# A change to a kernel

A Trainium2 kernel in raw Bass. Each change is traced through the code before it is run; then its result is given, and at the end why.

## The inputs

From the reference program:

~~~python
D_MODEL = 2048
BATCH = 1
SEQ = 256
DEPTH = 1
CHUNK = 64
EPS = 1e-6
S5_GROUPS = 32
S5_GROUP_DIM = 16
S5_WIDTH = S5_GROUPS * S5_GROUP_DIM
S5_STATE = 64
S5_DT_MIN = 1e-3
S5_DT_MAX = 1e-1
HG_HEADS = 6
HG_DK = 128
HG_DV = 128
HG_KEY_WIDTH = HG_HEADS * HG_DK
HG_WIDTH = HG_HEADS * HG_DV
ML_HEADS = 4
ML_DH = 192
ML_WIDTH = ML_HEADS * ML_DH
ML_CONV = 4
MIX_WIDTH = S5_WIDTH + HG_WIDTH + ML_WIDTH
N_BRANCH = 3
FFN_DIM = 5632
FFN_CONV = 3
IN_WIDTHS = (S5_WIDTH,
             HG_KEY_WIDTH, HG_KEY_WIDTH,
             HG_WIDTH, HG_WIDTH,
             ML_WIDTH, ML_WIDTH, ML_WIDTH,
             ML_HEADS, ML_HEADS,
             N_BRANCH * D_MODEL)
IN_TOTAL = 12040
_first_inputs = first_inputs
_narrow_inputs = first_inputs
Q_BLOCK = 128
D_PLE = 256
POOL_WIDTH = D_MODEL // 2
POOL_WINDOWS = (2, 4, 8, 16)
POOL_GROUPS = len(POOL_WINDOWS)
POOL_GROUP_WIDTH = POOL_WIDTH // POOL_GROUPS
V_HEAD = 128
MLA_HEADS = (D_MODEL // 2) // V_HEAD
QK_NOPE = 128
def setup_inputs(seed=0):
    out = dict(first_inputs(seed))
    for name, value in second_inputs(seed + 1).items():
        if name != "x":
            out[name + "_2"] = value
    return out
def setup_inputs(seed=0):
    import zlib
    import numpy as np
    out = dict(_drawn_inputs(seed))
    spreads = {}
    factors = {'mix_norm_gain_2': 8.0,
     'pool_scale_2': 7.062,
     'q_lat_gain_2': 8.0,
     'kv_lat_gain_2': 8.0,
     'w_uq_2': 4.839,
     'w_ukv_2': 3.541,
     'q_norm_gain_2': 8.0,
     'k_norm_gain_2': 8.0,
     'ffn_norm_gain_2': 8.0,
     'expert_u_2': 2.759,
     'ple_norm_gain_2': 64.0,
     'p_2': 3.546,
     'w_ple_gate_2': 5.296,
     'w_ple_proj_2': 3.546}
    for name, (base, spread) in spreads.items():
        noise = np.random.default_rng([zlib.crc32(name.encode()), seed]).standard_normal(out[name].shape)
        drawn = base * np.exp(spread * noise) if base else spread * noise
        out[name] = __import__('jax').numpy.asarray(drawn.astype(out[name].dtype))
    for name, factor in factors.items():
        out[name] = (out[name] * factor).astype(out[name].dtype)
    return out
~~~

## The kernel

This version passes the check below. Parts that the changes do not touch are left out, as marked.

~~~python
from contextlib import ExitStack
import numpy as np
import concourse.bass as bass
from concourse import mybir
F32 = mybir.dt.float32
F32R = mybir.dt.float32r
I32 = mybir.dt.int32
U32 = mybir.dt.uint32
ALU = mybir.AluOpType
ACT = mybir.ActivationFunctionType
AX = mybir.AxisListType
P = 128
T = 256
D = 2048
KD = D // P
# ... lines 16 to 21 left out
MH, MD = 4, 192
FT = 44
# ... lines 24 to 26 left out
NK = 128
# ... lines 28 to 35 left out
PANELS = {}
# ... lines 37 to 42 left out
    PANELS[_name] = _n
# ... lines 44 to 61 left out
def is_split(n):
    return any(split and first <= n < end for first, end, split in RUNS)
# ... lines 64 to 91 left out
OUT = {}
# ... lines 93 to 95 left out
    OUT[_name] = _n
# ... lines 97 to 104 left out
class Count:
    def __init__(self, eng, sem):
        self.eng, self.sem, self.base, self.i, self.per, self.k = eng, sem, 0, None, 0, 0
    def value(self):
        return self.base + self.k if self.i is None else self.i * self.per + (self.base + self.k)
    def mark(self, ins):
        ins.then_inc(self.sem, 1)
        self.k += 1
    def link(self, ins):
        self.mark(ins)
        self.eng.wait_ge(self.sem, self.value())
    def enter(self, i, per):
        self.base, self.k, self.i, self.per = self.base + self.k, 0, i, per
    def leave(self, times):
        assert self.k == self.per, (self.k, self.per)
        self.base, self.k, self.i = self.base + times * self.per, 0, None
def two_blocks_kernel(nc, xT, stream, params, consts, mixc, pT, pos, outT):
    ctx = ExitStack()
    with ctx:
        def sem(name):
            return ctx.enter_context(nc.semaphore(name))
        def sb(name, shape, dt=F32):
            return ctx.enter_context(nc.sbuf_tensor(name, shape, dt))
        ring = sb("ring", [P, SLOTS, D])
# ... lines 129 to 136 left out
            pass
        whi, wlo = (sb(name, [P, D], F32R) for name in ("whi", "wlo"))
# ... lines 139 to 151 stand in the diff
            return arena1[0:parts, at:at + n]
        def area2(at, n, parts=P):
            assert at + n <= ARENA2, (at, n)
            return arena2[0:parts, at:at + n]
        def area3(at, n, parts=P):
            assert at + n <= ARENA2 + KD * T, (at, n)
            return arena3[0:parts, at:at + n]
# ... lines 159 to 168 left out
        z2, y2 = area2(0, 17 * T), area2(W1 - 4096, KD * T)
        def z2t(k, n=1):
            return z2[:, k * T:(k + n) * T]
# ... lines 172 to 178 left out
        ZU, ZQ, ZF, ZI, ZG, ZC, ZV, ZO, ZIF, ZGA, ZGB = 0, 4, 10, 16, 22, 28, 34, 40, 46, 47, 63
# ... lines 180 to 198 left out
        men = area(W1 + 5384, T)
        mden = area(W1 + 5640, T)
# ... lines 201 to 207 stand in the diff
        posi = area2(at2 + 14336 + 5 * T, T, 64).bitcast(I32)
        pb = [qn, kn, qrope]
# ... lines 210 to 214 left out
        A = area3(0, NK * T)
        q2 = area3(0, 16 * T)
# ... lines 217 to 227 left out
        etm = area3(SCR + 13312, 3 * T)
        gsum = area3(SCR + 14080, 16)
# ... lines 230 to 239 stand in the diff
        w_hi = sem("w_hi")
        w_lo_pool, w_lo_dve = sem("w_lo_pool"), sem("w_lo_dve")
        quarter_used = sem("quarter_used")
        x_hi = sem("x_hi")
        x_lo_pool, x_lo_dve = sem("x_lo_pool"), sem("x_lo_dve")
        tile_hi, tile_lo = sem("tile_hi"), sem("tile_lo")
        res_parked, res_back = sem("res_parked"), sem("res_back")
        panel_done = sem("panel_done")
        evac_done = sem("evac_done")
# ... lines 249 to 251 left out
        S = {k: sem(k) for k in (
# ... lines 253 to 255 left out
            "hg_sc", "hg_masked", "hg_vt", "hg_vtc", "hg_o", "hg_oc", "hg_sq", "hg_ss", "hg_ms", "hg_rt",
# ... lines 257 to 263 stand in the diff
            "pp_out", "pp_ev", "out_ready")}
        def quarters(a, g):
            return a[:, g * QUARTER:(g + 1) * QUARTER]
        def turn(i, per, v):
            return v if i is None else i * per + v
        def wait_landed(eng, n, half, i=None, per=0):
            eng.wait_ge(landed[2 * (n % SLOTS) + half], turn(i, 16 * per // SLOTS, 16 * (n // SLOTS + 1)))
        def high_parts(act, n, i=None, per=0):
            s, before = split_index(n), split_before(n)
            for g in range(4):
                if g % 2 == 0:
                    wait_landed(act, n, g // 2, i, per)
                if before is not None and g < 3:
                    act.wait_ge(quarter_used, turn(i, 3 * per, 3 * (s - 1) + g + 1))
                elif before is not None:
                    act.wait_ge(panel_done, turn(i, per, before + 1))
                act.activation(quarters(whi, g), quarters(ring[:, n % SLOTS, :], g), ACT.Copy).then_inc(w_hi, 1)
        def rests(eng, n, i=None, per=0):
            first, done = (0, w_lo_pool) if eng is nc.gpsimd else (1, w_lo_dve)
            for g in (first, first + 2):
                eng.wait_ge(w_hi, turn(i, 4 * per, 4 * split_index(n) + g + 1))
                eng.tensor_tensor(quarters(wlo, g), quarters(ring[:, n % SLOTS, :], g), quarters(whi, g).bitcast(F32),
                                  ALU.subtract).then_inc(done, 1)
        def rests_loop(eng, n, count):
            turns = count // 4 if count >= 8 else 0
            if turns:
                with eng.Fori(0, turns) as i:
                    for j in range(4):
                        rests(eng, n + j, i, 4)
            for j in range(4 * turns, count):
# ... lines 294 to 304 stand in the diff
        def _(sp):
            def fill(n, half=None, i=None):
# ... lines 307 to 310 left out
            def refill(n, split, i=None):
                if not split:
                    sp.wait_ge(panel_done, turn(i, 2, n - 1))
# ... lines 314 to 326 left out
            for first, end, split in RUNS:
                first, end = first + SLOTS, min(end + SLOTS, NPANELS)
                turns = (end - first) // 2 if end - first >= 4 else 0
# ... lines 330 to 335 left out
            for q in range(4):
                sp.wait_ge(S["out_ready"], 4 * q + 4)
                sp.dma_start(outT[:, q * 4 * T:(q + 1) * 4 * T], res[:, q * 4 * T:(q + 1) * 4 * T]).then_inc(out_st, 16)
            sp.wait_ge(out_st, 64)
            sp.wait_ge(res_parked, 16)
        @block.tensor
        def _(pe):
            def arrive(n, i=None, per=0):
                for half in range(2):
                    wait_landed(pe, n, half, i, per)
            def slot(n, k, m=P, rows=slice(0, P)):
                return ring[rows, n % SLOTS, k * P:k * P + m]
            def project(n, p, src, i=None, pern=0, perp=0, norm=None):
                arrive(n, i, pern)
                if i is not None:
                    pe.wait_ge(evac_done, i * perp + (p - 3))
                elif p >= 4:
                    pe.wait_ge(evac_done, p - 3)
# ... lines 354 to 357 left out
                                   start=(k == 0), stop=(k == KD - 1))
# ... lines 359 to 369 stand in the diff
                    quarter_ready(n, g, i, 4)
# ... lines 371 to 378 stand in the diff
                    project_split(n, p, name)
                done = 1 if name else 0
                turns = (count - done) // 4
# ... lines 382 to 386 left out
            def project_loop(n, p, count, src, first=None):
                done = 4 if p == 0 else 0
                turns = (count - done) // 4
# ... lines 390 to 398 left out
            def square_quarter(r, sq, tiles, q, bank=4, i=None):
                pe.wait_ge(rms_sq, turn(i, 1, 4 * r + q + 1))
# ... lines 401 to 420 left out
            def accumulate_all(n, count, tiles_before):
                def one(k, i=None, first=False, end=False):
                    pe.wait_ge(tile_lo, turn(i, 4, tiles_before + k + 1))
# ... lines 424 to 430 stand in the diff
                turns = (count - 2) // 4
                with pe.Fori(0, turns) as i:
# ... lines 433 to 440 left out
            pe.wait_ge(panel_done, PANELS["s5"])
            pe.sem_inc(panel_done, 1)
            def s5_inputs(g):
                pe.wait_ge(evac_done, g + 1)
# ... lines 445 to 500 left out
            def hg_output(h):
# ... lines 502 to 504 left out
                pe.matmul(ps[:, 5, P:T], hvt[:, 0:P], hms[:, T:T + P], start=False, stop=True,
                          skip_group_check=True).then_inc(S["hg_o"], 1)
# ... lines 507 to 516 left out
            for h in range(HG):
                mm = pe.matmul(ps[:, 4 + h // 2, (h % 2) * T:(h % 2 + 1) * T], ones, zt(ZF + h), start=True, stop=True,
                               skip_group_check=True)
# ... lines 520 to 523 left out
            for c in range(2 * MH):
                h, half = c % MH, c // MH
# ... lines 526 to 694 left out
            def at_scores(h):
# ... lines 696 to 700 left out
                for b in range(2):
                    out = bank[:, b * P:b * P + P + b * P]
                    pe.matmul(out, q[:, b * P:(b + 1) * P], k[:, 0:P + b * P], start=True, stop=False, skip_group_check=True)
                    mm = pe.matmul(out, qq[0:64, b * P:(b + 1) * P], kk[0:64, 0:P + b * P], start=False, stop=True,
                                   skip_group_check=True)
                mm.then_inc(S["at_s"], 1)
            def at_values(h):
# ... lines 708 to 718 left out
                pe.matmul(ps[:, 7, P:T], vtm[:, 1024 + h * P:1024 + (h + 1) * P], pt[u][:, T:3 * P], start=False, stop=True,
                          skip_group_check=True).then_inc(S["at_o"], 1)
# ... lines 721 to 783 left out
        def _(dve):
            step = Count(dve, dve_step)
            evac = Count(dve, evac_done)
            L = step.link
            N = {}
            def tell(name, ins):
                if name not in N:
                    N[name] = Count(dve, S[name])
                N[name].link(ins)
            def tt(out, a, b, op):
                return dve.tensor_tensor(out, a, b, op)
            def ts(out, a, s1, s2, op0, op1=None):
                return dve.tensor_scalar(out, a, s1, s2, op0) if op1 is None else dve.tensor_scalar(out, a, s1, s2, op0, op1)
            def stt(out, a, s, b, op0, op1):
                return dve.scalar_tensor_tensor(out, a, s, b, op0, op1)
            rms_c = {k: Count(dve, s) for k, s in (("ms", rms_ms), ("out", rms_out))}
            def normalise(r, src, dst, gain, tiles, bank=4):
# ... lines 801 to 804 left out
                for k in range(tiles):
                    c = slice(k * T, (k + 1) * T)
                    last = stt(dst[:, c], src[:, c], pc(gain, k), rstd[:], ALU.mult, ALU.mult)
# ... lines 808 to 817 left out
            def add_residual(p, count):
                for j in range(4):
# ... lines 820 to 834 stand in the diff
            dve.wait_ge(x_in, 16)
# ... lines 836 to 858 left out
            for half in range(2):
                wait_landed(dve, n, half)
# ... lines 861 to 966 left out
            for k in range(6):
# ... lines 968 to 970 left out
                for d in range(1, 4):
                    last = stt(w[:, d:T], x[:, 0:T - d], pc("conv_w", (3 - d) * 6 + k), w[:, d:T], ALU.mult, ALU.add)
# ... lines 973 to 1023 left out
            def merge(m, i=None):
                v = (lambda c, per: c if i is None else i * per + c)
                gate = (lambda k: zt(k + m) if i is None else z[:, bass.ds(i * (4 * T) + (k + m) * T, T)])
                out = merged[:, m * T:(m + 1) * T] if i is None else merged[:, bass.ds(i * (4 * T) + m * T, T)]
                a, b = ps[:, 4 + 2 * (m % 2), 0:T], ps[:, 4 + 2 * (m % 2), T:2 * T]
                dve.wait_ge(panel_done, v(PANELS["merge"] + 2 * m + 2, 8))
                L(tt(mg[0], a, gate(ZGA), ALU.mult))
                L(tt(mg[1], b, gate(ZGB), ALU.mult))
                dve.wait_ge(evac_done, v(OUT["gc"] + m + 1, 4))
# ... lines 1033 to 1048 left out
            dve.wait_ge(evac_done, OUT["wout"])
            evac.base = OUT["wout"]
            add_residual(OUT["wout"], KD)
# ... lines 1052 to 1076 stand in the diff
                for b in range(8):
                    c = slice(b * BANK, (b + 1) * BANK)
                    tell("res_done", tt(res[:, c], src[:, c], ps[:, b, :], ALU.add))
            tile_c = Count(dve, tile_lo)
            def tile_rest(k, src, before, i=None):
                dve.wait_ge(tile_hi, turn(i, 4, before + k + 1))
                c = src[:, k * T:(k + 1) * T] if i is None else src[:, bass.ds(i * (4 * T) + k * T, T)]
                tile_c.mark(tt(tlo[k % 2], c, thi[k % 2].bitcast(F32), ALU.subtract))
            def accumulation_rests(n, count, src, before):
                tile_rest(0, src, before)
                turns = (count - 1) // 4
# ... lines 1088 to 1098 left out
            add_all(PANELS["down"] + FT, res)
            normalise(2, res, res, "final", KD, 0)
# ... lines 1101 to 1108 stand in the diff
                s3 = src[:, a * T:8 * T].rearrange("p (c t) -> p c t", t=T)
# ... lines 1110 to 1126 stand in the diff
                else:
                    dve.wait_ge(panel_done, PANELS["pool"] + 1)
# ... lines 1129 to 1131 left out
            ang, turns, cos, sin, kro = rope
# ... lines 1133 to 1141 left out
            for o in range(16):
                dve.wait_ge(S["at_q"], o + 1)
                bank = ps[:, 4 + o % 4, 0:T]
# ... lines 1145 to 1193 left out
            dve.wait_ge(evac_done, OUT["wout2"])
            evac.base, evac.k = OUT["wout2"], 0
            add_residual(OUT["wout2"], KD)
# ... lines 1197 to 1216 stand in the diff
                    top16(val[:, 16 * k:16 * k + 16], vidx[:, 16 * k:16 * k + 16], s12[:, k * NK:(k + 1) * NK])
                v4 = val[:, 256 * b:256 * b + 256].rearrange("p (h s k) -> p h s k", s=2, k=16)
                cb4 = cand[:, 2048 * b:2048 * b + 2048].rearrange("p (h i j) -> p h i j", i=16, j=16)
                L(tt(cb4, v4[:, :, 0, :].unsqueeze(3).to_broadcast([P, PH, 16, 16]),
# ... lines 1221 to 1229 stand in the diff
            L(dve.tensor_copy(gsum.unsqueeze(2), top))
            tell("pk_g", tt(c3, c3, gsum.unsqueeze(2).to_broadcast([P, 16, 16]), ALU.subtract))
# ... lines 1232 to 1235 left out
            L(dve.tensor_copy(vidf, vidx))
            e3 = eqt.rearrange("p (a j) -> p a j", j=16)
# ... lines 1238 to 1244 stand in the diff
                    i4 = vidf[:, 256 * b:256 * b + 256].rearrange("p (h s k) -> p h s k", s=2, k=16)[:, :, half, :]
                    L(tt(e4, e4, i4.unsqueeze(2).to_broadcast([P, PH, 16, 16]), ALU.mult))
                    L(dve.tensor_reduce(etm[:, half * T + b * P:half * T + (b + 1) * P], e3, AX.X, ALU.add))
            dve.wait_ge(S["pk_e"], 1)
            L(dve.tensor_reduce(gsum, c3, AX.X, ALU.add))
# ... lines 1250 to 1262 stand in the diff
                if g:
                    dve.wait_ge(S["tok_mm"], 4 * g if i is None else i * 16 + 4 * g)
                for t in range(4 * g, 4 * g + 4):
                    e = (lambda k: et[:, k * T + t:k * T + t + 1] if i is None else et[:, bass.ds(i * 16 + (k * T + t), 1)])
                    N["oh1_done"].mark(ts(oh1[:, t % 4 * P:(t % 4 + 1) * P], iota, e(0), e(2), ALU.is_equal, ALU.mult))
# ... lines 1268 to 1274 stand in the diff
                weigh(g)
            with dve.Fori(0, T // 16 - 1) as i:
# ... lines 1277 to 1288 left out
            def projected(half):
                dve.wait_ge(panel_done, PANELS["pp"] + half + 1)
                for b in range(4 * half, 4 * half + 4):
                    tell("pp_ev", dve.tensor_copy(ppj[:, b * BANK:(b + 1) * BANK], ps[:, b, :]))
            projected(0)
            normalise(7, res, nx(), "ple", KD)
            x_rest(dve, "ple", nx(), 1)
            rests(dve, PANELS["pg"])
            dve.wait_ge(panel_done, PANELS["pg"])
# ... lines 1298 to 1319 stand in the diff
            evac = Count(act, evac_done)
            sq_c, rt_c = Count(act, rms_sq), Count(act, rms_rt)
            N = {}
            def tell(name, ins):
                if name not in N:
                    N[name] = Count(act, S[name])
                N[name].link(ins)
            def fn(out, x, f, **kw):
                return act.activation(out, x, f, **kw)
# ... lines 1329 to 1337 left out
            def high_and_squares(n, p):
                with act.Fori(0, 4) as i:
# ... lines 1340 to 1342 left out
                    act.wait_ge(evac_done, i * 4 + (p + 4))
                    c = bass.ds(i * (4 * T), 4 * T)
                    sq_c.link(fn(nx()[:, c], res[:, c], ACT.Square))
                    sq_c.leave(4)
            def x_high_norm(r, name):
                for q in range(4):
                    act.wait_ge(rms_out, 4 * r + q + 1)
                    x_high(act, name, q, nx())
            def accumulation_high(n, count, src, before):
                def tile(k, i=None):
                    act.wait_ge(panel_done, turn(i, 4, n + k - 1))
                    c = src[:, k * T:(k + 1) * T] if i is None else src[:, bass.ds(i * (4 * T) + k * T, T)]
                    fn(thi[k % 2], c, ACT.Copy).then_inc(tile_hi, 1)
                tile(0)
                turns = (count - 1) // 4
                with act.Fori(0, turns) as i:
                    for k in range(1, 5):
                        tile(k, i)
                        high_parts(act, n + k, i, 4)
# ... lines 1362 to 1381 stand in the diff
            act.wait_ge(par_in, 16)
# ... lines 1383 to 1399 left out
            for m in range(4):
                if m < 3:
                    act.wait_ge(S["s5_glu"], m + 1)
                else:
                    act.wait_ge(panel_done, PANELS["glu"] + 1)
# ... lines 1405 to 1441 left out
            for c in range(2 * MH):
                h, half = c % MH, c // MH
                act.wait_ge(S["ml_qk"], c + 1)
                for mi, (tile, r0, rows, _) in enumerate(head_parts(h)):
                    x = ps[r0:r0 + rows, 4 + c % 4, mi * T:(mi + 1) * T]
                    dst = (mca[:, tile * T:(tile + 1) * T] if half else zt(ZC + tile))[r0:r0 + rows, :]
# ... lines 1448 to 1475 left out
            def gate(m, i=None):
                act.wait_ge(panel_done, PANELS["merge"] + 2 * m + 1 if i is None else i * 8 + (PANELS["merge"] + 2 * m + 1))
                if m >= 2:
                    act.wait_ge(S["branch_read"], m - 1 if i is None else i * 4 + (m - 1))
                evac.link(fn(mg[3 + m % 2], ps[:, (OUT["gc"] + m) % 4, 0:T], ACT.Sigmoid))
# ... lines 1481 to 1489 left out
            act.wait_ge(panel_done, PANELS["merge"] + 31)
# ... lines 1491 to 1497 left out
            with act.Fori(0, FT // 2) as i:
                N["ff_silu"].enter(i, 2)
# ... lines 1500 to 1506 stand in the diff
            accumulation_high(PANELS["down"], FT, gff, 0)
            high_parts(act, PANELS["in2"])
            squares(res, nx(), KD, lambda q: act.wait_ge(S["res_done"], 2 * q + 2))
            root(2)
# ... lines 1511 to 1518 stand in the diff
            ang, _, cos, sin, _ = rope
# ... lines 1520 to 1524 left out
            def take(o):
                act.wait_ge(S["at_q"], o + 1)
                bank = ps[:, 4 + o % 4, :]
# ... lines 1528 to 1566 left out
            x_high(act, "y", 3, y2)
# ... lines 1568 to 1576 stand in the diff
                else:
                    act.wait_ge(panel_done, PANELS["subk"] + 1)
# ... lines 1579 to 1590 stand in the diff
            experts(24, 40)
            act.wait_ge(S["pk_tc"], 1)
            experts(64, 64)
            N["oh2_act"], N["oh2_sq"] = Count(act, S["oh2_act"]), Count(act, S["oh2_sq"])
            def two(g, i=None):
                for t in range(2):
                    c = T + 4 * g + 2 + t
                    e = et[:, c:c + 1] if i is None else et[:, bass.ds(i * 8 + c, 1)]
                    ins = fn(osq[:, t * P:(t + 1) * P], iota, ACT.Square, bias=e, scale=-1.0)
                    N["oh2_sq"].mark(ins) if t == 0 else N["oh2_sq"].link(ins)
                if g >= 2:
                    act.wait_ge(S["tok_mm"], turn(i, 8, 4 * g - 4))
# ... lines 1603 to 1615 left out
            squares(res, nx(), KD, lambda q: act.wait_ge(S["res_done"], 2 * q + 10))
# ... lines 1617 to 1636 stand in the diff
        def _(pool):
# ... lines 1638 to 1659 left out
            pool.dma_start(outT, res[:]).then_inc(res_parked, 16)
            rests_loop(pool, PANELS["pq"] + 1, KD - 1)
            rests_loop(pool, PANELS["eu"], NK + 1)
            pool.wait_ge(panel_done, PANELS["ev"])
            pool.wait_ge(res_parked, 16)
# ... lines 1665 to 1697 left out
def _pack(blocks):
# ... lines 1699 to 1701 left out
    for i in range(n):
        part = a[:, i * D:(i + 1) * D]
# ... lines 1704 to 1743 left out
        for half in range(2):
# ... lines 1745 to 1778 left out
    for name, src in (("mix", "mix_norm"), ("ffn", "ffn_norm"), ("final", "final_norm"), ("mix2", "mix_norm_gain_2"),
                      ("ffn2", "ffn_norm_gain_2"), ("ple", "ple_norm_gain_2"), ("s5_d", "s5_d"), ("b_glu", "s5_b_glu"),
                      ("hg_lb", "hg_lower_bounds"), ("hg_norm", "hg_norm"), ("conv_b", "ml_conv_b"), ("ml_norm", "ml_norm"),
                      ("pool_scale", "pool_scale_2"), ("q_lat", "q_lat_gain_2"), ("kv_lat", "kv_lat_gain_2")):
# ... lines 1783 to 1792 left out
    for name, src in (("qn", "q_norm_gain_2"), ("kn", "k_norm_gain_2")):
# ... lines 1794 to 1835 left out
~~~

## The check

Each version is built for the chip and then run in the instruction-level simulator with its race detector on. The run must end, and the outputs must be finite and agree with the reference within bounds. A version can fail by a data race, a semaphore race, a deadlock, NaN or inf, wrong values, a read of memory that it has not written, or a refusal by the build. The simulator fills memory that was never written with NaN and refuses most reads of bytes that still belong to an earlier tile. The race detector takes semaphore waits and drains, with what follows from them, as order. Queue order serves between TensorE's matmuls and transposes, except in the row-tile case below; on another engine it does not order a compute instruction's write after an earlier compute instruction's read, whatever the distance. It also counts as data races, when nothing orders them, two engines on one PSUM bank and 32-partition quadrant, reads included; two matmuls from different row tiles of one tiling mode into one bank and quadrant; and two Pool instructions in which different Q7 cores both read or both write the same 16 partitions, the cores being counted from each operand's start partition. A wait on an engine's compute instruction covers its earlier compute instructions. Most reads of SBUF or PSUM bytes last written under another tensor's name are refused, padding included.

## Change 1, to the kernel above

~~~diff
--- before.py
+++ after.py
@@ -139,13 +139,13 @@
         with nc.sbuf_tensor("parked", [P, 8192], F32) as parked:
             res2 = parked[:, 2 * T:2 * T + KD * T]
             pTs = parked[:, 28 * T:30 * T]
-        xhi, xlo = (sb(name, [P, KD * T], F32R) for name in ("xhi", "xlo"))
+        xhl = sb("xhl", [P, KD, 2, T], F32R)
         with nc.sbuf_tensor("arena3", [P, ARENA2 + KD * T], F32) as arena3:
             pass
         arena2 = sb("arena2", [P, ARENA2])
         res = sb("res", [P, KD * T])
-        thi = [xhi[:, k * T:(k + 1) * T] for k in range(2)]
-        tlo = [xlo[:, (14 + k) * T:(15 + k) * T] for k in range(2)]
+        pair = [xhl[:, k, :, :] for k in (0, KD - 1)]
+        thi, tlo = ([a[:, part, :] for a in pair] for part in range(2))
         ps = ctx.enter_context(nc.psum_tensor("ps", [P, 8, BANK], F32))
         def area(at, n, parts=P):
             assert at + n <= ARENA1, (at, n)
@@ -201,7 +201,7 @@
         merged = area(24 * T, KD * T)
         mg = [area(W1 + k * T, T) for k in range(6)]
         gff = area2(0, FT * T)
-        fa, fb = area2(FT * T, T), area2(FT * T + T, T)
+        fa, fb, fx = (area2((FT + k) * T, T) for k in range(3))
         at2 = 17 * T
         qn, kn, qrope, krope, rq, sq, vtm = (area2(at2 + k * 2048, 2048) for k in range(7))
         rope = [area2(at2 + 14336 + k * T, T, 64) for k in range(5)]
@@ -230,10 +230,12 @@
         TAIL = NK * T
         et = area3(TAIL, 3 * T)
         oh1 = area3(TAIL + 768, 4 * P)
+        ex = [area3(TAIL + 768 + k * T, T) for k in range(2)]
         oh2 = area3(TAIL + 1280, 8 * P)
         osq = area3(TAIL + 2304, 2 * P)
         ppj = area3(0, KD * T)
         gt = area3(4096, 4 * T)
+        gx = [area3(4096 + (4 + k) * T, T) for k in range(2)]
         x_in, par_in, con_in, mix_in, pos_in, p_in, out_st = (sem(s) for s in (
             "x_in", "par_in", "con_in", "mix_in", "pos_in", "p_in", "out_st"))
         landed = [sem(f"landed{s}") for s in range(2 * SLOTS)]
@@ -257,7 +259,7 @@
             "yb_done", "ml_conv", "ml_ca", "ml_qk", "ml_qkc", "ml_ax", "ml_e", "ml_e1", "ml_ln", "ml_rows",
             "ml_at", "ml_atc", "ml_vt", "ml_vtc", "ml_bc", "ml_x", "ml_w", "ml_sc", "ml_p", "ml_nd", "ml_h",
             "ml_sq", "ml_ss", "ml_ms", "ml_rt", "ml_og", "yc_done", "sig_ab", "branch_read", "merged_done",
-            "ff_silu", "ff_out", "res_done",
+            "ff_silu", "ff_out", "ff_conv", "res_done", "ex_act", "gate_act",
             "po_d", "po_y", "po_yc", "rp_angle", "rp_sin", "at_q", "at_qc", "at_sq", "at_ss", "at_ms", "at_rt",
             "at_qn", "at_rot", "at_rotc", "at_done", "at_s", "at_mx", "at_e", "at_p", "at_t", "at_tc", "at_o", "at_oc",
             "pk_s", "pk_sc", "pk_g", "pk_e", "pk_et", "pk_t", "pk_tc", "oh1_done", "oh2_done", "oh2_turn", "oh2_act", "oh2_sq", "tok_mm", "tok_ev",
@@ -294,11 +296,13 @@
                 rests(eng, n + j)
         def x_high(act, name, q, src, i=None):
             c = slice(4 * q * T, 4 * (q + 1) * T) if i is None else bass.ds(i * (4 * T), 4 * T)
-            act.activation(xhi[:, c], src[:, c], ACT.Copy).then_inc(x_hi, 1)
+            k = slice(4 * q, 4 * (q + 1)) if i is None else bass.ds(i * 4, 4)
+            act.activation(xhl[:, k, 0, :], src[:, c].rearrange("p (k t) -> p k t", t=T), ACT.Copy).then_inc(x_hi, 1)
         def x_rest(eng, name, src, q):
-            c = slice(4 * q * T, 4 * (q + 1) * T)
+            k = slice(4 * q, 4 * (q + 1))
+            x = src[:, 4 * q * T:4 * (q + 1) * T].rearrange("p (k t) -> p k t", t=T)
             eng.wait_ge(x_hi, XQ[name] + q + 1)
-            eng.tensor_tensor(xlo[:, c], src[:, c], xhi[:, c].bitcast(F32), ALU.subtract) \
+            eng.tensor_tensor(xhl[:, k, 1, :], x, xhl[:, k, 0, :].bitcast(F32), ALU.subtract) \
                 .then_inc(x_lo_dve if q % 2 else x_lo_pool, 1)
         block = ctx.enter_context(nc.Block())
         @block.sync
@@ -359,11 +363,17 @@
                 mm.then_inc(panel_done, 1)
             def quarter_ready(n, g, i=None, per=0):
                 pe.wait_ge((w_lo_pool, w_lo_dve)[g % 2], turn(i, 2 * per, 2 * split_index(n) + g // 2 + 1))
-            def products(out, k, hi, lo, start, stop, **kw):
+            def products(out, k, hl, start, stop, **kw):
                 b = slice(k * P, (k + 1) * P)
-                pe.matmul(out, whi[:, b], hi, start=start, stop=False, **kw)
-                pe.matmul(out, whi[:, b], lo, start=False, stop=False, **kw)
-                return pe.matmul(out, wlo[:, b], hi, start=False, stop=stop, **kw)
+                pe.matmul(out, whi[:, b], hl[:, 0, :], start=start, stop=False, **kw)
+                pe.matmul(out, whi[:, b], hl[:, 1, :], start=False, stop=False, **kw)
+                return pe.matmul(out, wlo[:, b], hl[:, 0, :], start=False, stop=stop, **kw)
+            def wide_products(bank, k):
+                b = slice(k * P, (k + 1) * P)
+                pe.matmul(ps[:, bank, :], whi[:, b], xhl[:, k, :, :].rearrange("p a t -> p (a t)"), start=(k == 0), stop=False,
+                          skip_group_check=True)
+                return pe.matmul(ps[:, bank, T:2 * T], wlo[:, b], xhl[:, k, 0, :], start=False, stop=(k == KD - 1),
+                                 skip_group_check=True)
             def project_split(n, p, name, i=None):
                 pe.wait_ge(evac_done, turn(i, 4, p - 3))
                 for g in range(4):
@@ -371,8 +381,7 @@
                     if name:
                         pe.wait_ge((x_lo_pool, x_lo_dve)[g % 2], XQ[name] // 2 + g // 2 + 1)
                     for k in range(4 * g, 4 * g + 4):
-                        t = slice(k * T, (k + 1) * T)
-                        mm = products(ps[:, p % 4, 0:T], k, xhi[:, t], xlo[:, t], k == 0, k == KD - 1)
+                        mm = wide_products(p % 4, k)
                     mm.then_inc(quarter_used if g < 3 else panel_done, 1)
             def split_loop(n, p, count, name=None):
                 if name:
@@ -424,7 +433,7 @@
                     for g in range(4):
                         quarter_ready(n + k, g, i, 4)
                         for m in range(4 * g, 4 * g + 4):
-                            mm = products(ps[:, m // 2, (m % 2) * T:(m % 2 + 1) * T], m, thi[k % 2], tlo[k % 2],
+                            mm = products(ps[:, m // 2, (m % 2) * T:(m % 2 + 1) * T], m, pair[k % 2],
                                           first and m % 2 == 0, end, skip_group_check=True)
                         mm.then_inc(quarter_used if g < 3 else panel_done, 1)
                 one(0, first=True)
@@ -820,15 +829,34 @@
                     evac_add(p + j, j)
                 with dve.Fori(0, count // 4 - 1) as i:
                     evac.enter(i, 4)
+                    step.enter(i, 4)
                     for j in range(4, 8):
                         evac_add(p + j, j, i)
                     evac.leave(count // 4 - 1)
+                    step.leave(count // 4 - 1)
             def evac_add(p, j, i=None):
                 n = panel_of(p)
                 rests(dve, n + 1, i, 4)
                 dve.wait_ge(panel_done, turn(i, 4, n + 1))
                 c = res[:, j * T:(j + 1) * T] if i is None else res[:, bass.ds(i * (4 * T) + j * T, T)]
-                evac.link(tt(c, c, ps[:, p % 4, 0:T], ALU.add))
+                L(tt(c, c, ps[:, p % 4, 0:T], ALU.add))
+                evac.link(tt(c, c, ps[:, p % 4, T:2 * T], ALU.add))
+            def join(out, p):
+                evac.link(dve.tensor_reduce(out, ps[:, p % 4, :].rearrange("p (a t) -> p t a", a=2), AX.X, ALU.add))
+            def rests_and_outputs(n, p, count, dst, last=None):
+                turns = (count - 1) // 4
+                with dve.Fori(0, turns) as i:
+                    evac.enter(i, 4)
+                    for j in range(4):
+                        rests(dve, n + j + 1, i, 4)
+                        dve.wait_ge(panel_done, turn(i, 4, n + j + 1))
+                        join(dst[:, bass.ds(i * (4 * T) + j * T, T)], p + j)
+                    evac.leave(turns)
+                for j in range(4 * turns, count):
+                    if j < count - 1 or last:
+                        rests(dve, n + j + 1)
+                    dve.wait_ge(panel_done, n + j + 1)
+                    join(dst[:, j * T:(j + 1) * T], p + j)
             def panel_of(p):
                 return p - OUT["wout"] + PANELS["wout"] if p < OUT["up"] else p - OUT["wout2"] + PANELS["wout2"]
             dve.wait_ge(par_in, 16)
@@ -1052,25 +1080,29 @@
             normalise(1, res, nx(), "ffn", KD)
             for q in (1, 3):
                 x_rest(dve, "ffn", nx(), q)
-            N["ff_out"] = Count(dve, S["ff_out"])
+            N["ff_out"], N["ff_conv"] = Count(dve, S["ff_out"]), Count(dve, S["ff_conv"])
             def ffn_pair(u, i):
                 for half, f in ((0, fa), (1, fb)):
                     p = OUT["up"] + 2 * u + half
                     rests(dve, PANELS["up"] + 2 * u + half + 1, i, 4)
                     w = (lambda c: par[:, bass.ds(i * 16 + (COL["fconv"] + 8 * u + 4 * half + c), 1)])
-                    x = ps[:, p % 4, 0:T]
                     dve.wait_ge(panel_done, i * 4 + (PANELS["up"] + 2 * u + half + 1))
-                    L(ts(f, x, w(2), w(3), ALU.mult, ALU.add))
-                    L(stt(f[:, 1:T], x[:, 0:T - 1], w(1), f[:, 1:T], ALU.mult, ALU.add))
-                    evac.link(stt(f[:, 2:T], x[:, 0:T - 2], w(0), f[:, 2:T], ALU.mult, ALU.add))
+                    join(fx, p)
+                    L(ts(f, fx, w(2), w(3), ALU.mult, ALU.add))
+                    L(stt(f[:, 1:T], fx[:, 0:T - 1], w(1), f[:, 1:T], ALU.mult, ALU.add))
+                    last = stt(f[:, 2:T], fx[:, 0:T - 2], w(0), f[:, 2:T], ALU.mult, ALU.add)
+                    if half == 0:
+                        tell("ff_conv", last)
+                    else:
+                        L(last)
                 dve.wait_ge(S["ff_silu"], i * 2 + (u + 1))
                 tell("ff_out", tt(gff[:, bass.ds(i * (2 * T) + u * T, T)], fa, fb, ALU.mult))
             with dve.Fori(0, FT // 2) as i:
-                for c, per in ((step, 8), (evac, 4), (N["ff_out"], 2)):
+                for c, per in ((step, 10), (evac, 4), (N["ff_out"], 2), (N["ff_conv"], 2)):
                     c.enter(i, per)
                 for u in range(2):
                     ffn_pair(u, i)
-                for c in (step, evac, N["ff_out"]):
+                for c in (step, evac, N["ff_out"], N["ff_conv"]):
                     c.leave(FT // 2)
             def add_all(n, src):
                 dve.wait_ge(panel_done, n)
@@ -1101,8 +1133,14 @@
             normalise(3, res, nx(), "mix2", KD)
             for q in (1, 3):
                 x_rest(dve, "mix2", nx(), q)
-            rests_loop(dve, PANELS["in2"] + 1, 8)
-            dve.wait_ge(evac_done, OUT["in2"] + 8)
+            evac.base, evac.k = OUT["in2"], 0
+            def project2(j):
+                if j < 16:
+                    rests(dve, PANELS["in2"] + j + 1)
+                dve.wait_ge(panel_done, PANELS["in2"] + j + 1)
+                join(z2t(j), OUT["in2"] + j)
+            for j in range(8):
+                project2(j)
             src = z2
             for k in range(4):
                 dst, d, a = pb[k % 2], 1 << k, 2 * k
@@ -1110,17 +1148,18 @@
                 d3 = dst[:, a * T:8 * T].rearrange("p (c t) -> p c t", t=T)
                 L(tt(d3[:, :, d:T], s3[:, :, d:T], s3[:, :, 0:T - d], ALU.add))
                 L(dve.tensor_copy(d3[:, :, 0:d], s3[:, :, 0:d]))
-                rests(dve, PANELS["in2"] + 9 + 2 * k)
+                project2(8 + 2 * k)
                 c = slice(a * T, (a + 2) * T)
                 cnt = mc("invcnt", T, k * T).unsqueeze(1).to_broadcast([P, 2, T])
                 L(tt(pb[2][:, c].rearrange("p (c t) -> p c t", t=T), dst[:, c].rearrange("p (c t) -> p c t", t=T), cnt, ALU.mult))
-                rests(dve, PANELS["in2"] + 10 + 2 * k)
+                project2(9 + 2 * k)
                 last = tt(pb[2][:, c], pb[2][:, c], z2[:, c], ALU.subtract)
                 if k < 3:
                     L(last)
                 else:
                     tell("po_d", last)
                 src = dst
+            project2(16)
             for c in range(8):
                 if c < 7:
                     dve.wait_ge(S["po_y"], c + 1)
@@ -1197,20 +1236,37 @@
             normalise(6, res, nx(), "ffn2", KD)
             for q in (1, 3):
                 x_rest(dve, "ffn2", nx(), q)
-            rests_loop(dve, PANELS["pq"] + 1, 16 - 1)
-            rests(dve, PANELS["eu"])
+            evac.base, evac.k = OUT["pq"], 0
+            rests_and_outputs(PANELS["pq"], OUT["pq"], 16, q2, True)
+            def expert(e, i=None):
+                rests(dve, PANELS["eu"] + e + 1, i, 4)
+                if e:
+                    joined(e - 1, i)
+            def joined(e, i=None):
+                dve.wait_ge(panel_done, turn(i, 4, PANELS["eu"] + e + 1))
+                if e >= 2:
+                    dve.wait_ge(S["ex_act"], turn(i, 4, e - 1))
+                join(ex[e % 2], OUT["eu"] + e)
+            def expert_loop(e, count):
+                with dve.Fori(0, count // 4) as i:
+                    evac.enter(i, 4)
+                    for j in range(4):
+                        expert(e + j, i)
+                    evac.leave(count // 4)
+                for j in range(count // 4 * 4, count):
+                    expert(e + j)
             def top16(vals, idx, src):
                 L(dve.max(vals[:, 0:8], src))
                 L(dve.max_index(idx[:, 0:8], vals[:, 0:8], src))
                 L(dve.match_replace(src, vals[:, 0:8], src, -3e38))
                 L(dve.max(vals[:, 8:16], src))
                 L(dve.max_index(idx[:, 8:16], vals[:, 8:16], src))
-            eu = PANELS["eu"] + 1
+            eu = 0
             for b in range(2):
                 for c in range(16):
                     k = 16 * b + c
                     if c % 2:
-                        rests(dve, eu)
+                        expert(eu)
                         eu += 1
                     if c % 4 == 0:
                         dve.wait_ge(S["pk_sc"], 4 * b + c // 4 + 1)
@@ -1221,9 +1277,8 @@
                      v4[:, :, 1, :].unsqueeze(2).to_broadcast([P, PH, 16, 16]), ALU.add))
                 for h in range(PH):
                     k = PH * b + h
-                    if h % 2:
-                        rests(dve, eu)
-                        eu += 1
+                    expert(eu)
+                    eu += 1
                     top16(cval[:, 16 * k:16 * k + 16], cidx[:, 16 * k:16 * k + 16], cand[:, 256 * k:256 * k + 256])
             c3 = cval.rearrange("p (h k) -> p h k", k=16)
             top = cval.rearrange("p (h k) -> p h k", k=16)[:, :, 0:1]
@@ -1238,7 +1293,7 @@
             e4 = eqt.rearrange("p (h k j) -> p h k j", k=16, j=16)
             for half in range(2):
                 for b in range(2):
-                    rests(dve, eu)
+                    expert(eu)
                     eu += 1
                     L(tt(e3, cdf[half][:, P * b:P * b + P].unsqueeze(2).to_broadcast([P, P, 16]),
                          iota[:, 0:16].unsqueeze(1).to_broadcast([P, P, 16]), ALU.is_equal))
@@ -1250,13 +1305,14 @@
             L(dve.reciprocal(gsum, gsum))
             tell("pk_et", tt(etm[:, 2 * T:3 * T].rearrange("p (h k) -> p h k", k=16), c3,
                              gsum.unsqueeze(2).to_broadcast([P, 16, 16]), ALU.mult))
-            rests_loop(dve, eu, PANELS["eu"] + NK // 2 + 1 - eu)
+            expert_loop(eu, NK // 2 - eu)
             dve.wait_ge(S["pk_t"], 1)
             dve.wait_ge(res_parked, 16)
             for k in range(2):
                 L(dve.tensor_copy(et[:, k * T:(k + 1) * T], ps[:, 4 + k, 0:T]))
             tell("pk_tc", dve.tensor_copy(et[:, 2 * T:3 * T], ps[:, 6, 0:T]))
-            rests_loop(dve, PANELS["eu"] + NK // 2 + 1, NK // 2)
+            expert_loop(NK // 2, NK // 2)
+            joined(NK - 1)
             N["oh1_done"], N["tok_ev"] = Count(dve, S["oh1_done"]), Count(dve, S["tok_ev"])
             a3 = A.rearrange("p (e t) -> p t e", t=T)
             def rows(g, i=None):
@@ -1268,7 +1324,7 @@
             def weigh(g, i=None):
                 c = a3[:, 4 * g:4 * g + 4, :] if i is None else a3[:, bass.ds(i * 16 + 4 * g, 4), :]
                 N["tok_ev"].mark(tt(c, c, ps[:, 4 + g % 4, :].rearrange("p (t e) -> p t e", e=P), ALU.mult))
-            dve.wait_ge(evac_done, OUT["pg"])
+            dve.wait_ge(S["ex_act"], NK)
             rows(0)
             for g in range(3):
                 rows(g + 1)
@@ -1298,22 +1354,35 @@
             x_rest(dve, "ple", nx(), 3)
             projected(1)
             N["out_ready"] = Count(dve, S["out_ready"])
-            def finish(j, i=None):
+            evac.base, evac.k = OUT["pg"], 0
+            def gate(j, i=None):
                 if j < KD - 1:
                     rests(dve, PANELS["pg"] + j + 1, i, 4)
-                dve.wait_ge(evac_done, turn(i, 4, OUT["pg"] + j + 1))
+                dve.wait_ge(panel_done, turn(i, 4, PANELS["pg"] + j + 1))
+                if j >= 2:
+                    dve.wait_ge(S["gate_act"], turn(i, 4, j - 1))
+                join(gx[j % 2], OUT["pg"] + j)
+            def finish(j, i=None):
+                dve.wait_ge(S["gate_act"], turn(i, 4, j + 1))
                 c, r = (a[:, j * T:(j + 1) * T] if i is None else a[:, bass.ds(i * (4 * T) + j * T, T)] for a in (ppj, res))
                 L(tt(c, c, gt[:, j % 4 * T:(j % 4 + 1) * T], ALU.mult))
                 tell("out_ready", tt(r, r, c, ALU.add))
-            with dve.Fori(0, KD // 4 - 1) as i:
-                step.enter(i, 4)
-                N["out_ready"].enter(i, 4)
-                for j in range(4):
-                    finish(j, i)
-                step.leave(KD // 4 - 1)
-                N["out_ready"].leave(KD // 4 - 1)
+            gate(0)
+            for j in range(1, 4):
+                gate(j)
+                finish(j - 1)
+            with dve.Fori(0, KD // 4 - 2) as i:
+                for c in (step, evac, N["out_ready"]):
+                    c.enter(i, 4)
+                for j in range(4, 8):
+                    gate(j, i)
+                    finish(j - 1, i)
+                for c in (step, evac, N["out_ready"]):
+                    c.leave(KD // 4 - 2)
             for j in range(KD - 4, KD):
-                finish(j)
+                gate(j)
+                finish(j - 1)
+            finish(KD - 1)
         @block.scalar
         def _(act):
             step = Count(act, act_step)
@@ -1362,20 +1431,20 @@
                 for k in range(1 + 4 * turns, count):
                     tile(k)
                     high_parts(act, n + k)
+            def high_loop(n, count):
+                with act.Fori(0, count // 4) as i:
+                    for j in range(4):
+                        high_parts(act, n + j, i, 4)
             def read_outputs(n, p, count, dst, at):
-                turns = 0 if count < 8 else (count - 1) // 4 if is_split(n) else count // 4
+                turns = 0 if count < 8 else count // 4
                 if turns:
                     with act.Fori(0, turns) as i:
                         evac.enter(i, 4)
                         for j in range(4):
-                            if is_split(n):
-                                high_parts(act, n + j + 1, i, 4)
                             act.wait_ge(panel_done, i * 4 + (n + j + 1))
                             evac.link(fn(dst[:, bass.ds(i * (4 * T) + (at + j) * T, T)], ps[:, (p + j) % 4, 0:T], ACT.Copy))
                         evac.leave(turns)
                 for j in range(4 * turns, count):
-                    if is_split(n) and j < count - 1:
-                        high_parts(act, n + j + 1)
                     act.wait_ge(panel_done, n + j + 1)
                     evac.link(fn(dst[:, (at + j) * T:(at + j + 1) * T], ps[:, (p + j) % 4, 0:T], ACT.Copy))
             s = [s5s[:, 16 * k:16 * k + 16] for k in range(5)]
@@ -1500,7 +1569,7 @@
                 for u in range(2):
                     high_parts(act, PANELS["up"] + 2 * u + 1, i, 4)
                     high_parts(act, PANELS["up"] + 2 * u + 2, i, 4)
-                    act.wait_ge(evac_done, i * 4 + (OUT["up"] + 2 * u + 1))
+                    act.wait_ge(S["ff_conv"], i * 2 + (u + 1))
                     tell("ff_silu", fn(fa, fa, ACT.Silu))
                 N["ff_silu"].leave(FT // 2)
             act.wait_ge(S["ff_out"], FT)
@@ -1511,8 +1580,8 @@
             squares(res, nx(), KD, lambda q: act.wait_ge(rms_out, 9 + q))
             root(3)
             x_high_norm(3, "mix2")
-            evac.base, evac.k = OUT["in2"], 0
-            read_outputs(PANELS["in2"], OUT["in2"], 17, z2, 0)
+            high_loop(PANELS["in2"] + 1, 16)
+            act.wait_ge(evac_done, OUT["in2"] + 17)
             for r in range(2):
                 squares(z2t(8 + 4 * r, 4), sq[:, 4 * r * T:(4 * r + 4) * T], 4)
                 root(4 + r)
@@ -1568,9 +1637,7 @@
             high_and_squares(PANELS["wout2"] + 1, OUT["wout2"])
             root(6)
             x_high_norm(6, "ffn2")
-            evac.base, evac.k = OUT["pq"], 0
-            read_outputs(PANELS["pq"], OUT["pq"], 16, q2, 0)
-            high_parts(act, PANELS["eu"])
+            high_loop(PANELS["pq"] + 1, 16)
             for g in range(8):
                 if g < 7:
                     act.wait_ge(S["pk_s"], g + 1)
@@ -1579,12 +1646,13 @@
                 tell("pk_sc", fn(s12[:, g * BANK:(g + 1) * BANK], ps[:, 4 + g % 4, :], ACT.Copy))
             def experts(e, count):
                 with act.Fori(0, count // 4) as i:
-                    evac.enter(i, 4)
+                    N["ex_act"].enter(i, 4)
                     for j in range(4):
                         high_parts(act, PANELS["eu"] + e + j + 1, i, 4)
-                        act.wait_ge(panel_done, i * 4 + (PANELS["eu"] + e + j + 1))
-                        evac.link(fn(A[:, bass.ds(i * (4 * T) + (e + j) * T, T)], ps[:, j, 0:T], ACT.Gelu_apprx_tanh))
-                    evac.leave(count // 4)
+                        act.wait_ge(evac_done, i * 4 + (OUT["eu"] + e + j + 1))
+                        tell("ex_act", fn(A[:, bass.ds(i * (4 * T) + (e + j) * T, T)], ex[j % 2], ACT.Gelu_apprx_tanh))
+                    N["ex_act"].leave(count // 4)
+            N["ex_act"] = Count(act, S["ex_act"])
             experts(0, 24)
             act.wait_ge(S["pk_g"], 1)
             tell("pk_e", fn(cval, cval, ACT.Exp))
@@ -1617,20 +1685,21 @@
             root(7)
             x_high_norm(7, "ple")
             high_parts(act, PANELS["pg"])
+            N["gate_act"] = Count(act, S["gate_act"])
             def embed(m, i=None):
                 if m < KD - 1:
                     high_parts(act, PANELS["pg"] + m + 1, i, 4)
-                act.wait_ge(panel_done, turn(i, 4, PANELS["pg"] + m + 1))
+                act.wait_ge(evac_done, turn(i, 4, OUT["pg"] + m + 1))
                 if m >= 4:
                     act.wait_ge(S["out_ready"], turn(i, 4, m - 3))
-                evac.link(fn(gt[:, m % 4 * T:(m % 4 + 1) * T], ps[:, m % 4, 0:T], ACT.Sigmoid))
+                tell("gate_act", fn(gt[:, m % 4 * T:(m % 4 + 1) * T], gx[m % 2], ACT.Sigmoid))
             for m in range(4):
                 embed(m)
             with act.Fori(0, 2) as i:
-                evac.enter(i, 4)
+                N["gate_act"].enter(i, 4)
                 for m in range(4, 8):
                     embed(m, i)
-                evac.leave(2)
+                N["gate_act"].leave(2)
             for m in range(KD - 4, KD):
                 embed(m)
         @block.gpsimd
~~~

### Trace

1. The hunks in the diff's order.
 - `xhi`, `xlo` become `xhl [P,16,2,256]`; `thi`, `tlo` become views of tiles 0 and 15.
 - New scratch: `fx`, `ex`, `gx`. New semaphores: `ff_conv`, `ex_act`, `gate_act`.
 - `x_high`, `x_rest`: indexing by tile and part.
 - `products`, `wide_products`, `project_split`: a 512-column product fills banks 0-3.
 - accumulate: takes `pair[k % 2]`.
 - `evac_add`, `join`, `rests_and_outputs`: the DVE adds the two bank halves and increments `evac_done`.
 - FFN: `fx` and `ff_conv`; `step` goes from 8 to 10 per trip.
 - in2: `project2` on the DVE. pq and eu: `rests_and_outputs`, `expert`, `joined`. pg: `gate`, `finish`.
 - Scalar: `high_loop`, experts from `ex`, embed from `gx`.

2. Do the wide groups accumulate correctly? At k=0 the first matmul has start=True over all 512 fp32 columns, exactly one 2 KiB bank. It puts whi·hi in 0:256 and whi·lo in 256:512. Then `wlo` times hi adds to 256:512 with start=False, onto set bits. The Trainium skill's PSUM page gives that rule (a matmul without `first_mm` adds where the bit is set). The sum of both halves equals the old three products. The 512-column moving operand is contiguous, since parts 0 and 1 of one tile adjoin. This holds.

3. Counters in `evac_add`: one L and one evac per output. The loop enters `step` with 4 and j runs 4..7, giving 4 marks. Both adds read one PSUM tensor each, and the L between them waits. Closed.

4. FFN counts. Per half: one `join` (evac), then L(ts), L(stt), and the last stt. For half 0 the last goes to `ff_conv`, for half 1 to L. `step` per u is 2+3=5, or 10 per trip. `ff_conv` is 1 per u, or 2. `ff_silu` waits `i*2+u+1`, so trip 0 needs 1 and 2, and trip 21 needs 43 and 44. `fa` of the next u is rewritten after `tell("ff_out")` has been waited for, which itself follows Silu. `fx` is rewritten after a linked reader. All agree.

5. in2: `project2(j)` for j=0..7 takes rests +1..+8, the four k trips take +9..+16, and j=16 takes none. Scalar `high_loop(in2+1,16)` gives the same 16 panels in four trips. Evacuation j precedes the wide product of p=j+4, which waits `evac_done >= p-3`. `z2` tiles 0-7 are joined before k=0. No cycle appears.

6. eu: the expert calls are 16 in the c loops (8 per b), 16 in the h loops (8 per b), and 4 in the half/b loops, so eu=36. Then `expert_loop(36, 28)` reaches 64, and 64 more reach 128; `joined(127)` completes. Expert 0 does rests of eu+1 only; rests of eu itself come from `rests_and_outputs(..., True)` at j=15. `joined(e)` waits `ex_act >= e-1`, the reader of the buffer two back. In the loop starting at 36, i=1 and j=0 give joined(39) with wait 38+0 for `ex_act`, which is the right count. The last expert call rests eu+128, matching Scalar's high_parts eu+e+j+1 up to +128. Scalar's experts(0,24) run before `pk_g`, then 40, then 64: 128 in all.
 - Is there a cycle at `pk_g`? The DVE passes expert(31) before `pk_g`. That call joins e=30 and rests eu+32, but Scalar stops after 24 experts, at high_parts eu+24, until `pk_g` arrives. This would be a deadlock, so the DVE calls need recounting.

7. Recount. `for c in range(16)`: `if c % 2` gives 8 calls per b; `for h in range(PH)` gives PH=8 calls per b, as `c3` has 16 (b,h) rows of 16 and the `cand` block of 2048 is 8×256. So 32 calls precede the `pk_g` tell. Is this stopped by Scalar? high_parts order is `pq+1..pq+16` (the last being `eu`), the `pk_sc` copies, then `eu+1..eu+24`. DVE call e=24 does rests(eu+25), which waits `w_hi >= 4*split_index(eu+25)+2`. Panel eu+25's high parts come only in experts(24,40), and the printed `act.wait_ge(S["pk_g"], 1)` stands between experts(0,24) and experts(24,40). The skipped calls therefore meet a wait that only the DVE's own later `pk_g` satisfies.

8. The interlock also needs a test at the first trips. Scalar trip e=0: `high_parts(eu+1)`, then `wait_ge(evac_done, OUT["eu"]+1)`, then Gelu. That value comes from `joined(0)`. `joined(0)` is issued only in `expert(1)`, behind `rests(eu+2)`. `rests(eu+2)` waits `w_hi >= 4*split_index(eu+2)+2`, raised by `high_parts(eu+2)`, which Scalar issues at e=1, after its wait on `evac_done`. Scalar waits for the DVE and the DVE for Scalar, already at the first expert. `evac_done` stands at OUT["pq"]+16 after `rests_and_outputs`, and PE and Pool issue no high parts. The cycle has no way out on the printed lines, and step 7's is a second one behind it.

9. Remaining places. pg: `gate(j)` rests pg+j+1 and joins j; Scalar embed(m) issues high_parts(pg+m+1) and then waits join m. DVE rests need only what Scalar has issued before that wait, so that pairing is sound. `finish(j-1)` waits `gate_act >= j`, and embed(m) waits `out_ready >= m-3`; no cycle.

10. Overlay: `pTs` is floats 7168..7680 of `parked`. Formerly that was xlo tiles 12-13, written by the DVE's `x_rest(..., 3)` after `panel_done >= PANELS["pg"]`. Now it is tile 14, whose hi part (7168..7424) is written by Scalar's `x_high` q=3, behind `rms_out` only. The second pp panel may still read `pTs`. The PE lines are left out, though bank 4 serves both norm 7 and that panel, which suggests a possible data race. It lies after the expert stage.

11. Ranking: the expert cycle is met in the second block's eu stage on every schedule, before pp and its overlay. Earlier stages (wout, up, in2, pq) trace clean. The forecast is a deadlock between the Scalar and Vector queues at the first expert outputs.

Verdict before the run: it deadlocks (chance of passing: 3 in 100).

### Result

The version failed with a data race.

~~~text
RaceCondition: Single-core race (core 0)
READ(ring) without proper synchronization with prior op WRITE(ring) that updates landed2 to 2576, but this READ only waited on landed2 >= 2560. The prior op is SDMA packets on HWDGE queue of SP (qSPDynamicHW) engines 0,1,2,3,4,5,6,7,8,9,10,11,12,13,14,15 (#646 on engine 0).
Prior Instruction I-233 :  SP DMACopy out=[dt.float32@ring_set+2048:[[4096, 128], [1, 1024]], R64[SP_bcreg0_lo:SP_bcreg0_hi]] in=[dt.float32@stream_set:R[SP_tmp_231][[2048, 128], [1, 1024]], R64[SP_bcreg0_lo:SP_bcreg0_hi]] queue=qSPDynamicHW mode=Copy oob_is_err=True cce_op=AluOpType.bypass single_packet=False ant_dge_precooked=True  update:S[landed2]+=16
Current Instruction I-13845 :  PL TensorTensor wait:S[w_hi]>=R[Pool_tmp_13842] out=[dt.float32r@wlo_set:[[2048, 128], [1, 512]]] in=[dt.float32@ring_set+2048:[[4096, 128], [1, 512]], dt.float32@whi_set:[[2048, 128], [1, 512]]] op=AluOpType.subtract  update:S[w_lo_pool]++1
~~~

## Trying a fix

The message concerns Pool reading ring slot 1 in panel 321: 2576 = 16 * 161, while its order reaches only 2560, panel 319. Before the change, Scalar did `pq+1..pq+15` and then `PANELS["eu"]`. `high_loop(PANELS["pq"] + 1, 16)` and the `True` of `rests_and_outputs` take `pq+16`, likely the `subk` panel 320. That panel is in slot 0, so `w_hi` keeps its count but never covers `landed2` for `eu`. Both engines must take the panel `eu` itself. At least three further faults wait behind. Steps 7 and 8 name two cycles: `expert` can join its own output, and the head loop must return to 24 calls before `pk_g`. Step 10 names the third: Scalar's last `ple` quarter must wait for the panels reading `pTs`. `ex` likely lies over `res`, so its first write needs `res_parked`.

~~~diff
--- before.py
+++ after.py
@@ -854,6 +854,8 @@
                     evac.leave(turns)
                 for j in range(4 * turns, count):
-                    if j < count - 1 or last:
+                    if j < count - 1:
                         rests(dve, n + j + 1)
+                    elif last is not None:
+                        rests(dve, last)
                     dve.wait_ge(panel_done, n + j + 1)
                     join(dst[:, j * T:(j + 1) * T], p + j)
@@ -1238,9 +1240,9 @@
                 x_rest(dve, "ffn2", nx(), q)
             evac.base, evac.k = OUT["pq"], 0
-            rests_and_outputs(PANELS["pq"], OUT["pq"], 16, q2, True)
+            rests_and_outputs(PANELS["pq"], OUT["pq"], 16, q2, PANELS["eu"])
+            dve.wait_ge(res_parked, 16)
             def expert(e, i=None):
                 rests(dve, PANELS["eu"] + e + 1, i, 4)
-                if e:
-                    joined(e - 1, i)
+                joined(e, i)
             def joined(e, i=None):
                 dve.wait_ge(panel_done, turn(i, 4, PANELS["eu"] + e + 1))
@@ -1278,6 +1280,7 @@
                 for h in range(PH):
                     k = PH * b + h
-                    expert(eu)
-                    eu += 1
+                    if h % 2:
+                        expert(eu)
+                        eu += 1
                     top16(cval[:, 16 * k:16 * k + 16], cidx[:, 16 * k:16 * k + 16], cand[:, 256 * k:256 * k + 256])
             c3 = cval.rearrange("p (h k) -> p h k", k=16)
@@ -1313,5 +1316,4 @@
             tell("pk_tc", dve.tensor_copy(et[:, 2 * T:3 * T], ps[:, 6, 0:T]))
             expert_loop(NK // 2, NK // 2)
-            joined(NK - 1)
             N["oh1_done"], N["tok_ev"] = Count(dve, S["oh1_done"]), Count(dve, S["tok_ev"])
             a3 = A.rearrange("p (e t) -> p t e", t=T)
@@ -1417,4 +1419,6 @@
                 for q in range(4):
                     act.wait_ge(rms_out, 4 * r + q + 1)
+                    if name == "ple" and q == 3:
+                        act.wait_ge(panel_done, PANELS["pg"])
                     x_high(act, name, q, nx())
             def accumulation_high(n, count, src, before):
@@ -1436,4 +1440,6 @@
                     for j in range(4):
                         high_parts(act, n + j, i, 4)
+                for j in range(count // 4 * 4, count):
+                    high_parts(act, n + j)
             def read_outputs(n, p, count, dst, at):
                 turns = 0 if count < 8 else count // 4
@@ -1638,5 +1644,6 @@
             root(6)
             x_high_norm(6, "ffn2")
-            high_loop(PANELS["pq"] + 1, 16)
+            high_loop(PANELS["pq"] + 1, 15)
+            high_parts(act, PANELS["eu"])
             for g in range(8):
                 if g < 7:
~~~

Scalar and DVE again split pq+1..pq+15 and then eu, as Pool does, so `w_hi` covers the right landing. Each expert's join now follows only high parts that Scalar issued before waiting. The calls count 16 + 8 = 24 before `pk_g`, 4 after, then 36 and 64: 128 joins. The new wait at `ple` should be free of a cycle, though the PE's order there is left out. Overlays behind left-out lines remain the main risk. Chance of passing: 77 in 100.

The patched version passed the check.

The run confirms the patch as a whole on this check; it was not run on a chip. It cures the race: Scalar and the DVE split `eu` itself. It gives up the one-expert lag of the joins and eight head-loop expert calls.

"must return to 24 calls" is too strong: `experts(0, 32)` before `pk_g` would also break that cycle. The `res_parked` wait is a guess at left-out layout and may be more order than needed. No hunk was tested alone, so none is proven separately.

## Why change 1 failed

The deciding rule, on the Trainium skill's DMA page, is that a DMA's data has landed only at the full semaphore count. `rests` has no landed wait and waits only on `w_hi`. Before the change, Scalar's `high_parts(act, PANELS["eu"])` made the landed wait for the panel Pool split next.

A chip would be harmed too: Pool may read stale bytes, and even after landing `whi` holds `subk`'s high parts during `eu`'s products (not run).

The trace in hindsight. Step 6 says "rests of eu itself come from `rests_and_outputs(..., True)` at j=15", and step 7 lists `pq+1..pq+16` with "the last being `eu`". Both assume pq+16 equals `eu`, and step 11 then calls pq clean. So its forecast of a deadlock as the reported failure did not hold: the race came first. The removed pair `rests_loop(dve, PANELS["pq"] + 1, 16 - 1)` and `rests(dve, PANELS["eu"])`, Pool's unchanged pair of calls, and the Scalar wait on `PANELS["subk"] + 1` just before the experts point to a panel between.

The cycles of steps 7 and 8 follow from the printed lines but lie behind the race, and no run showed them. The patched version has neither: `expert` joins its own output, and 24 calls precede `pk_g` on both queues.

Step 10's overlay is likely a real fault as well, also shown by no run. The patched version holds Scalar's q == 3 write until `panel_done` reaches `PANELS["pg"]`.

To carry over. When a change folds a special last call into a counted loop, compare the list of panels each engine handles, by name and in order; equal semaphore totals can hide one engine working on another panel, so that the landed wait another engine relies on is missing.
